# A change to a kernel

A Trainium2 kernel in raw Bass. Each change is traced through the code before it is run; then its result is given, and at the end why.

## The inputs

From the reference program:

~~~python
D_MODEL = 1024
BATCH = 1
SEQ = 1024
DEPTH = 1
HEAD_DIM = 64
BLK = 128
CONV_CH = D_MODEL // 4
CONV_K = 31
SWA_HEADS = 4
SWA_KV_HEADS = 2
SWA_WINDOW = 128
RET_HEADS = 4
RET_QK = 64
RET_V = 128
NSA_HEADS = 4
NSA_CMP_LEN = 32
NSA_CMP_STRIDE = 16
NSA_CMP_HIDDEN = 256
NSA_SLC_LEN = 64
NSA_TOPN = 8
NSA_WINDOW = 512
NSA_FORCE = 1e4
N_EXPERTS = 64
TOP_K = 6
N_GROUPS = 8
TOPK_GROUPS = 4
D_EXPERT = D_MODEL // 4
ROUTE_SCALE = 2.5
MOE_BLK = 128
N_BRANCH = 4
ALPHA = (2 * DEPTH) ** 0.25
BETA = (8 * DEPTH) ** -0.25
LN_EPS = 1e-5
NEG_INF = -1e30
IN_WIDTHS = (
    2 * CONV_CH,
    SWA_HEADS * HEAD_DIM, SWA_KV_HEADS * HEAD_DIM, SWA_KV_HEADS * HEAD_DIM,
    RET_HEADS * RET_QK, RET_HEADS * RET_QK, RET_HEADS * RET_V, RET_HEADS * RET_V,
    NSA_HEADS * HEAD_DIM,
    HEAD_DIM, HEAD_DIM, HEAD_DIM, HEAD_DIM, HEAD_DIM, HEAD_DIM,
    3 * NSA_HEADS,
    N_BRANCH * D_MODEL,
)
kernel_name = 'hybrid_conv_swa_retention_nsa_moe_deepnorm'
~~~

The reference program's inputs, by name, type and shape:

~~~text
x: float32 [1, 1024, 1024]
w_in: float32 [1, 1024, 7308]
conv_dw: float32 [1, 31, 256]
conv_db: float32 [1, 256]
conv_ln_g: float32 [1, 256]
conv_ln_b: float32 [1, 256]
swa_sink: float32 [1, 4]
ret_gn_g: float32 [1, 512]
ret_gn_b: float32 [1, 512]
nsa_pe_k: float32 [1, 32, 64]
nsa_w1_k: float32 [1, 2048, 256]
nsa_w2_k: float32 [1, 256, 64]
nsa_pe_v: float32 [1, 32, 64]
nsa_w1_v: float32 [1, 2048, 256]
nsa_w2_v: float32 [1, 256, 64]
p_conv: float32 [1, 256, 1024]
p_swa: float32 [1, 256, 1024]
p_ret: float32 [1, 512, 1024]
p_nsa: float32 [1, 256, 1024]
w_out: float32 [1, 1024, 1024]
ln1_g: float32 [1, 1024]
ln1_b: float32 [1, 1024]
router_w: float32 [1, 64, 1024]
router_b: float32 [1, 64]
moe_wg: float32 [1, 64, 1024, 256]
moe_wu: float32 [1, 64, 1024, 256]
moe_wd: float32 [1, 64, 256, 1024]
sh_wg: float32 [1, 1024, 256]
sh_wu: float32 [1, 1024, 256]
sh_wd: float32 [1, 256, 1024]
ln2_g: float32 [1, 1024]
ln2_b: float32 [1, 1024]
~~~

## The kernel

This version passes the check below. Parts that the changes do not touch are left out, as marked.

~~~python
from contextlib import ExitStack
import numpy as np
import concourse.bass as bass
from concourse import mybir
F32, F32R, I32, BF16 = mybir.dt.float32, mybir.dt.float32r, mybir.dt.int32, mybir.dt.bfloat16
ALU, ACT, AX = mybir.AluOpType, mybir.ActivationFunctionType, mybir.AxisListType
P = 128
D = 1024
S = 1024
KD = D // P
NT = S // P
HALF = 512
CONV_K, CONV_C = 31, 2
DH = 64
NCMP, CMP_LEN, CMP_STRIDE, CMP_HID = 63, 32, 16, 256
# ... lines 16 to 27 left out
IN_NAMES = ['x', 'w_in', 'conv_dw', 'conv_db', 'conv_ln_g', 'conv_ln_b', 'swa_sink', 'ret_gn_g', 'ret_gn_b',
# ... lines 29 to 33 left out
def constants():
# ... lines 35 to 65 left out
    return {k: np.ascontiguousarray(v, dtype=np.float32) for k, v in out.items()}
def constants_moe():
# ... lines 68 to 80 left out
    return {k: np.ascontiguousarray(v, dtype=np.float32) for k, v in out.items()}
def packed(tables):
    at, offs = 0, {}
    for k, v in tables.items():
# ... lines 85 to 100 left out
    out += gates[9:12]
    out += [('nsa_q', c, one(O_NQ + c * P)) for c in range(2)]
    out += [('kcvc', 0, one(O_KC)), ('kskw', 0, pairs(O_KS, O_KW)),
            ('vsvw', 0, pairs(O_VS, O_VW)), ('gate', 0, one(O_GT))]
    return out + gates[12:]
HID_STEP = 4
CHUNKS = chunk_list()
NCH = len(CHUNKS)
WHERE = {(k, i): c for c, (k, i, _) in enumerate(CHUNKS)}
def attention_pairs():
    swa = [dict(kind='swa', n=n, c=c, heads=(c, c + 2), b0=max(0, n - 1), nb=min(n + 1, 2))
           for n in range(NT) for c in range(2)]
    nsa = []
    for n in range(NT):
        for c in range(2):
            nsa.append(dict(kind='win', n=n, c=c, heads=(2 * c, 2 * c + 1), b0=max(0, n - 4), nb=min(n + 1, 5)))
            nsa.append(dict(kind='sel', n=n, c=c, heads=(2 * c, 2 * c + 1), b0=0, nb=n + 1))
    for p, pr in enumerate(swa + nsa):
        pr['p'] = p
    return swa, nsa
SWA, NSA = attention_pairs()
PAIRS = SWA + NSA
SLOTS = 6
def unit(u):
# ... lines 125 to 132 stand in the diff
            if state['q'] < last:
                items.append(('mm', state['q']))
                state['q'] += 1
    def upto(c):
        adv(max(0, 4 * c - state['q']))
    def fill(kind, *a):
        items.append(('fill', state['fill'], kind, a))
        state['fill'] += 1
    upto(WHERE['ret_q', 0])
    items.append(('conv_h',))
    for k in range(CONV_K):
        items.append(('tap', k))
        adv(2 if k % 3 == 0 else 1)
    adv(2)
    for c in ('conv_mean', 'conv_var', 'conv_out'):
        items.append((c,))
        adv(4)
    def retention(p):
        items.append(('ret_a', p, 0))
        for n in range(NT):
            adv(1)
            if n + 1 < NT:
                items.append(('ret_a', p, n + 1))
            items.append(('ret_b', p, n))
        items.append(('ret_norm', p))
        adv(11)
        for g in range(4):
            fill('ret', p, g)
        items.append(('ret_store', p))
# ... lines 162 to 166 left out
    for g in range(2):
        fill('swa_v', g)
        adv(1)
    def attention(pairs, rate):
        debt = 0.0
        waiting = []
        def product():
            pr, blocks = waiting.pop()
            items.append(('pv', state['pv'], pr['p'], blocks))
            pr['last_pv'] = state['pv']
            state['pv'] += 1
            if pr['c'] == 1 and pr['kind'] != 'win' and blocks[-1] == pr['nb'] - 1:
                items.append(('out', pr['kind'], pr['n']))
        def both(what, k):
            for e in range(2):
                items.append((what, 2 * pairs[k]['p'] + e))
        for k in range(-1, len(pairs) + 1):
            if k + 1 < len(pairs):
                pr = pairs[k + 1]
                if pr['kind'] == 'sel' and pr['c'] == 0:
                    items.append(('sel_table', pr['n']))
                items.append(('score', pr['p']))
# ... lines 189 to 193 left out
            if k >= 1:
                prev = pairs[k - 1]
                groups = [tuple(range(a, min(a + 2, prev['nb']))) for a in range(0, prev['nb'], 2)]
                prev['first_fill'] = state['fill']
                prev['last_fill'] = state['fill'] + len(groups) - 1
                for g, blocks in enumerate(groups):
                    fill('pair', prev['p'], blocks, state['pv'] + len(waiting))
# ... lines 201 to 211 left out
    fill('gate')
    for g in range(2):
        fill('vsvw', g)
    fill('pe')
    adv(9)
    for l in range(0, CMP_LEN, HID_STEP):
        items.append(('hidden', l))
        adv(1)
    items.append(('hidden_t',))
    adv(1)
    items.append(('compress',))
    adv(1)
    for n in range(NT):
        items.append(('cmp_score', n))
        adv(3)
        fill('cmp', n)
    attention(NSA, (last - state['q']) / (len(NSA) - 2))
    adv(last)
    return items
# ... lines 231 to 238 left out
        self.eng, self.sem, self.n = eng, sem, 0
# ... lines 240 to 243 left out
def front(nc, d, c_ap, c_at, yt, gates, y_done, half_merged, wo_in, piece_in, sem, keep):
    with ExitStack() as ctx:
# ... lines 246 to 249 left out
        def const(name):
            at, width = c_at[name]
            return cst[:, at:at + width]
        ident = const('ident')
        x_hi, x_lo = sb('x_hi', [P, KD, S], F32R), sb('x_lo', [P, KD, S], F32R)
        w_hi, w_lo = sb('w_hi', [P, 2, KD, P], F32R), sb('w_lo', [P, 2, KD, P], F32R)
        w_raw = sb('w_raw', [P, 2, KD, P])
# ... lines 257 to 259 left out
        state, o_stats = sb('state', [P, 2, P]), sb('o_stats', [P, 16, 6])
# ... lines 261 to 282 left out
            if len(shape) == 2:
                return ap.rearrange('p (a b) -> p a b', b=shape[1])
            if len(shape) == 3:
                return ap.rearrange('p (a b c) -> p a b c', b=shape[1], c=shape[2])
            return ap
        x_nat = view(reg_a, 0, NT, D)
        conv_gate, conv_h, conv_y = view(reg_b, 0, 2, S), view(reg_b, 2048, 2, S + CONV_K - 1), view(reg_b, 4160, 2, S)
        conv_r = view(reg_b, 2048, S)
        RET = [dict(v=view(r, 0, 2, S), g=view(r, 2048, 2, S), q=view(r, 4096, S), k=view(r, 5120, S),
                    out=view(r, 4096, 2, S), th=view(r, 6144, 2, S)) for r in (reg_a, reg_b)]
        v_n, inner = view(reg_s, 0, 2, 2, P), view(reg_s, 512, 2, 2, P)
        q_xi, k_z = view(reg_s, 1024, 2, P), view(reg_s, 1280, 2, P)
        gn_g, gn_b = view(reg_s, 2048, 4, P), view(reg_s, 2560, 4, P)
        swa_q, swa_k, swa_vt, swa_v = (view(reg_a, 0, 2, S), view(reg_a, 2048, S), view(reg_a, 3072, S),
                                       view(reg_a, 4096, NT, P))
        nsa_q, kcvc, k_slc, k_win = (view(reg_b, 0, 2, S), view(reg_b, 2048, S), view(reg_b, 3072, S),
                                     view(reg_b, 4096, S))
        vsvw_t, vsvw, gate_t = view(reg_b, 5120, S), view(reg_b, 6144, NT, P), view(reg_b, 7168, S)
        w1 = view(reg_a, 0, CMP_LEN, CMP_HID)
        p_cmp_t = view(reg_a, 0, NT, 4, P)
        soft = [view(reg_s, 1024 * i, 1024) for i in range(5)] + [view(reg_a, 7168, 1024)]
        w_t, w_t3, dist_n = view(reg_a, 5120, 2, HALF), view(reg_a, 5120, 2, 4, P), view(reg_a, 6144, 1024)
        hid_n = view(reg_s, 0, 2, CMP_HID)
        z_cmp = view(reg_s, 3072, CMP_LEN, 64)
# ... lines 307 to 312 stand in the diff
        fill_done, fill_out = sem('fill_done'), sem('fill_out')
        dve_order, act_order = sem('dve_order'), sem('act_order')
        taps_done, conv_params = sem('taps_done'), sem('conv_params')
        conv_mean_done, conv_sq, conv_var_done, conv_sd, conv_norm, conv_th, conv_fin = (
            sem('conv_mean_done'), sem('conv_sq'), sem('conv_var_done'), sem('conv_sd'), sem('conv_norm'),
            sem('conv_th'), sem('conv_fin'))
        conv_stored = sem('conv_stored')
        ret_a_done, ret_mid, ret_v_out, ret_b_done, ret_state = (sem('ret_a_done'), sem('ret_mid'), sem('ret_v_out'),
                                                                 sem('ret_b_done'), sem('ret_state'))
        ret_mv, ret_sd, ret_th, ret_fin, ret_stored = (sem('ret_mv'), sem('ret_sd'), sem('ret_th'), sem('ret_fin'),
                                                       sem('ret_stored'))
        score_done, max_done, exp_done, soft_done = (sem('score_done'), sem('max_done'), sem('exp_done'),
                                                     sem('soft_done'))
        pv_done, tile_out = sem('pv_done'), sem('tile_out')
        tile_stored = [sem('tile_stored0'), sem('tile_stored1')]
        w1_in, z_ready, hid_done, hid_out, cmp_done, cmp_out = (sem('w1_in'), sem('z_ready'), sem('hid_done'),
                                                                sem('hid_out'), sem('cmp_done'), sem('cmp_out'))
        cscore_done, cmax_done, cexp_done, csoft_done = (sem('cscore_done'), sem('cmax_done'), sem('cexp_done'),
                                                         sem('csoft_done'))
        keys_copied = sem('keys_copied')
        hid_gelu, hid_t_done = sem('hid_gelu'), sem('hid_t_done')
        eps_ready, state_zero = sem('eps_ready'), sem('state_zero')
        W = work_at
        work = [nc.alloc_sbuf_tensor_at(f'work{i}', [P, KD * S], F32, offset=W + 4 * KD * S * i)[:, :] for i in range(2)]
# ... lines 337 to 348 left out
        PIECES = [(a, b, slice(h * HALF, (h + 1) * HALF)) for h in range(2) for a, b in SPLIT]
# ... lines 350 to 353 left out
        gate_index = {c: g for g, c in enumerate(c for c in range(NCH) if CHUNKS[c][0] == 'merge')}
        FILLS = 1 + max(item[1] for item in SCHEDULE if item[0] == 'fill')
# ... lines 356 to 358 left out
        def home(c, h):
            kind, i, _ = CHUNKS[c]
            cols = slice(h * HALF, (h + 1) * HALF)
            if kind == 'conv_gate':
                return conv_gate[:, i, cols]
            if kind == 'conv_a':
                return conv_h[:, i, CONV_K - 1 + h * HALF:CONV_K - 1 + (h + 1) * HALF]
            if kind in ('ret_q', 'ret_k'):
                return RET[i][kind[-1]][:, cols]
            if kind in ('ret_v', 'ret_g'):
                return RET[i[0]][kind[-1]][:, i[1], cols]
            if kind in ('swa_q', 'nsa_q'):
                return (swa_q if kind == 'swa_q' else nsa_q)[:, i, cols]
            return {'swa_k': swa_k, 'swa_v': swa_vt, 'kcvc': kcvc, 'vsvw': vsvw_t,
                    'gate': gate_t}[kind][:, cols]
        X_PIECES = [(0, 0, 2), (0, 2, 4), (0, 4, 6), (0, 6, 8), (1, 0, 4), (1, 4, 8)]
        def raw_total(c):
            return sum(16 * len(CHUNKS[k][2]) for k in range(c % 2, c + 1, 2))
        @block.sync
        def _(sp):
            at, width = c_at['ident']
            sp.dma_start(ident, c_ap[:, at:at + width]).then_inc(ident_in, 16)
            def load(c):
                for dst, src, width in CHUNKS[c][2]:
# ... lines 383 to 394 stand in the diff
                sp.wait_ge(w_lo_ready, c - 1)
                sp.wait_ge(w_hi_ready, c - 1)
                load(c)
            def weights(j):
                cols = slice(j * P, (j + 1) * P)
                if j == 2:
                    sp.wait_ge(p_lo_first, 1)
                elif j > 2:
                    sp.wait_ge(p_lo_ready, j - 2)
                for (a, b), name in zip(SPLIT, ('p_conv', 'p_swa', 'p_ret', 'p_nsa')):
                    sp.dma_start(p_raw[j % 2][:, a:b, :], d[name][0, :, cols].rearrange('(c p) n -> p c n', p=P)
                                 ).then_inc(p_in[j % 2], 16)
            def gate(j, h):
                if j:
                    sp.wait_ge(half_merged, 2 * j + h - 1)
                sp.dma_start(g_sb[:, h, :, :], gates[j, :, :, h * HALF:(h + 1) * HALF].rearrange('b p s -> p b s')
                             ).then_inc(g_in[h], 16)
            def piece(i):
                a, b, cols = PIECES[i]
                sp.dma_start(y_raw(a, b, cols), yt[a:b, :, cols].rearrange('c p s -> p c s')).then_inc(piece_in[i], 16)
            sp.wait_ge(half_done, 2 * NCH)
            weights(0)
            sp.wait_ge(conv_stored, 16)
            piece(0)
            for i in range(2):
# ... lines 420 to 437 left out
                if j + 1 < KD:
                    weights(j + 1)
                gate(j, 1)
                if 2 <= j < 6:
                    k = 2 * (j - 2)
                    sp.wait_ge(y_lo_ready, 8)
                    sp.dma_start(w_out[:, k:k + 2, :], d['w_out'][0, k * P:(k + 2) * P, :].rearrange('(k p) n -> p k n', p=P)
                                 ).then_inc(wo_in, 16)
        @block.gpsimd
        def _(pool):
            pool.dma_start(conv_n[0:31, :], d['conv_dw'][0]).then_inc(small_in, 16)
            for i, name in enumerate(('conv_db', 'conv_ln_g', 'conv_ln_b')):
                pool.dma_start(conv_n[31 + i:32 + i, :], d[name]).then_inc(small_in, 16)
            pool.dma_start(pe_n[:, 0:64], d['nsa_pe_k'][0]).then_inc(small_in, 16)
            pool.dma_start(pe_n[:, 64:128], d['nsa_pe_v'][0]).then_inc(small_in, 16)
            for i in range(2):
                pool.dma_start(w2k[:, :, 64 * i:64 * i + 64],
                               d['nsa_w2_k'][0].rearrange('(m p) n -> p m n', p=P)).then_inc(small_in, 16)
            pool.dma_start(w2v[:, :, :], d['nsa_w2_v'][0].rearrange('(m p) n -> p m n', p=P)).then_inc(small_in, 16)
            pool.dma_start(sink8[:, :], d['swa_sink'].broadcast_to([P, 4])).then_inc(small_in, 16)
            pool.dma_start(gn_g[:, :, :], d['ret_gn_g'].broadcast_to([P, 512]).rearrange('p (a b) -> p a b', b=P)).then_inc(gn_in, 16)
            pool.dma_start(gn_b[:, :, :], d['ret_gn_b'].broadcast_to([P, 512]).rearrange('p (a b) -> p a b', b=P)).then_inc(gn_in, 16)
            stored = [0, 0]
            def split(c):
# ... lines 462 to 467 stand in the diff
                                   ALU.subtract).then_inc(w_lo_ready, 1)
            for item in SCHEDULE:
                if item[0] == 'mm' and item[1] % 4 == 3 and item[1] // 4 + 2 < NCH:
                    split(item[1] // 4 + 2)
                if item == ('mm', 4 * WHERE['kskw', 0] + 3):
                    pool.wait_ge(half_out, 2 * WHERE['kskw', 0] + 2)
                    pool.dma_start(k_slc[64:128, :], k_slc[0:64, :]).then_inc(keys_copied, 16)
                    pool.dma_start(k_win[0:64, :], k_win[64:128, :]).then_inc(keys_copied, 16)
                if item[0] == 'conv_out':
                    pool.wait_ge(conv_fin, 1)
                    pool.dma_start(yt[0:2].rearrange('c p s -> p c s'), conv_y).then_inc(conv_stored, 16)
                elif item[0] == 'ret_store':
                    pair = item[1]
                    pool.wait_ge(fill_out, 4 * pair + 4)
                    pool.dma_start(yt[4 + 2 * pair:6 + 2 * pair].rearrange('c p s -> p c s'),
                                   RET[pair]['out']).then_inc(ret_stored, 16)
                elif item[0] == 'out':
                    kind, n = item[1:]
                    t = n + NT * (kind != 'swa')
                    pool.wait_ge(tile_out, t + 1)
                    if kind == 'swa':
                        for e in range(2):
                            pool.dma_start(yt[2 + e].rearrange('(c d) s -> d c s', c=2)[:, :, n * P:(n + 1) * P],
                                           out_t[64 * e:64 * e + 64, n % 2]).then_inc(tile_stored[n % 2], 16)
                    else:
                        pool.dma_start(yt[8:10, :, n * P:(n + 1) * P].rearrange('c p s -> p c s'),
                                       out_t[:, n % 2]).then_inc(tile_stored[n % 2], 16)
                    stored[n % 2] += 32 if kind == 'swa' else 16
                    if kind == 'swa' and n == NT - 1:
                        pool.wait_ge(pv_done, SWA[-1]['last_pv'] + 1)
                        for i, name in enumerate(('nsa_w1_k', 'nsa_w1_v')):
                            pool.dma_start(w1[64 * i:64 * i + 64], d[name][0].rearrange('(l e) h -> e l h', e=DH)
                                           ).then_inc(w1_in, 16)
            for i in range(2):
                pool.wait_ge(tile_stored[i], stored[i])
            pool.wait_ge(conv_stored, 16)
            pool.wait_ge(ret_stored, 32)
            for j in range(1, KD):
                pool.wait_ge(p_hi_ready, j)
                pool.tensor_tensor(p_lo[j % 2][:, :, :], p_raw[j % 2][:, :, :], p_hi[j % 2][:, :, :].bitcast(F32),
                                   ALU.subtract).then_inc(p_lo_ready, 1)
        @block.tensor
# ... lines 510 to 520 stand in the diff
                    cols = slice(h * HALF, (h + 1) * HALF)
                    for j, (w, x) in enumerate(((w_hi, x_hi), (w_hi, x_lo), (w_lo, x_hi))):
                        ins = pe.matmul(bank[h][:, :], w[:, c % 2, k, :], x[:, k, cols],
                                        start=(k == 0 and j == 0), stop=(k == KD - 1 and j == 2))
                if part == 1:
                    ins.then_inc(half_done, 1)
            def transposes(pairs_):
                for out, in_, idn in pairs_:
                    ins = pe.transpose(out, in_, idn)
                return ins
            pe.wait_ge(ident_in, 16)
            for item in SCHEDULE:
                what = item[0]
                if what == 'mm':
                    quarter(item[1])
                elif what == 'xt':
                    g = item[1]
                    h, k = g // 8, g % 8
                    for i, piece in enumerate(X_PIECES):
                        if piece[:2] == (h, k):
                            pe.wait_ge(x_in[i], 16)
                    if g >= 4:
                        pe.wait_ge(x_lo_ready, g - 3)
                    transposes([(bank[2 + g % 4][:, j * P:(j + 1) * P], x_nat[:, 4 * h + j, k * P:(k + 1) * P], ident)
                                for j in range(4)]).then_inc(x_t, 1)
# ... lines 546 to 564 left out
                elif what == 'ret_a':
                    pair, n = item[1:]
                    i = NT * pair + n
                    s, R, blk = i % 2, RET[pair], slice(n * P, (n + 1) * P)
# ... lines 569 to 580 left out
                    for e in range(2):
                        rows = slice(64 * e, 64 * e + 64)
# ... lines 583 to 585 left out
                elif what == 'ret_b':
# ... lines 587 to 595 left out
                    pe.matmul(O[:, 0:2 * P], q_xi[:, s, :], state[:, :, :], start=True, stop=False)
                    for e in range(2):
                        pe.matmul(O[:, e * P:(e + 1) * P], inner[:, s, e, :], v_n[:, s, e, :], start=False, stop=e == 1)
                    for e in range(2):
                        rows = slice(64 * e, 64 * e + 64)
                        ins = pe.matmul(O[rows, 2 * P:3 * P], k_z[:, s, rows], v_n[:, s, e, :], start=True, stop=True)
                    ins.then_inc(ret_b_done, 1)
                elif what == 'fill':
                    f, kind, a = item[1:]
                    B = bank[6]
# ... lines 606 to 613 left out
                    elif kind in ('swa_v', 'vsvw'):
                        pe.wait_ge(half_out, 2 * WHERE[kind, 0] + 2)
                        src = swa_vt if kind == 'swa_v' else vsvw_t
                        todo = [(B[:, j * P:(j + 1) * P], src[:, (4 * a[0] + j) * P:(4 * a[0] + j + 1) * P], ident)
# ... lines 618 to 635 left out
                elif what == 'hidden':
# ... lines 637 to 639 left out
                    for l in range(item[1], item[1] + HID_STEP):
                        for kv in range(2):
                            rows = slice(64 * kv, 64 * kv + 64)
# ... lines 643 to 658 left out
                elif what == 'cmp_score':
# ... lines 660 to 663 left out
                    for h in range(4):
                        rows = slice(64 * (h % 2), 64 * (h % 2) + 64)
                        B = bank[2 + 2 * (n % 2) + h % 2]
# ... lines 667 to 669 left out
                elif what == 'score':
# ... lines 671 to 682 left out
                    for at in range(0, L, HALF):
                        w = min(HALF, L - at)
                        for e in range(2):
                            rows = slice(64 * e, 64 * e + 64)
# ... lines 687 to 689 left out
                elif what == 'pv':
# ... lines 691 to 704 left out
                    for j, b in enumerate(blocks):
                        for e in range(2):
                            cols = {'swa': slice(64 * e, 64 * e + 64), 'sel': slice(0, 64), 'win': slice(64, 128)}[kind]
# ... lines 708 to 731 left out
        def _(act):
            order = Order(act, act_order)
            def half(c, h):
                kind, i, _ = CHUNKS[c]
                act.wait_ge(half_done, 2 * c + h + 1)
                if kind == 'merge':
                    m = gate_index[c] * 2 + h
                    if m >= 2:
                        act.wait_ge(gate_stored[m % 2], 16 * (m // 2))
                    order.after(act.activation(gate_out[:, m % 2, :], bank[h][:, :], ACT.Tanh, scale=0.5))
                    act.nop().then_inc(half_out, 1)
                    act.dma_start(gates[i[0], i[1], :, h * HALF:(h + 1) * HALF], gate_out[:, m % 2, :]
                                  ).then_inc(gate_stored[m % 2], 16)
                    return
                if h == 0:
                    if (kind, i) == ('ret_q', 0):
                        act.wait_ge(x_t, 16)
                    if (kind, i) == ('ret_q', 1):
                        act.wait_ge(conv_stored, 16)
                    if (kind, i) == ('swa_q', 0):
                        act.wait_ge(ret_stored, 16)
                    if (kind, i) == ('nsa_q', 0):
                        act.wait_ge(ret_stored, 32)
                if kind == 'kskw':
                    cols = slice(h * HALF, (h + 1) * HALF)
                    act.activation(k_slc[0:64, cols], bank[h][0:64, :], ACT.Copy)
                    act.activation(k_win[64:128, cols], bank[h][64:128, :], ACT.Copy).then_inc(half_out, 1)
                    return
                f, kw = (ACT.Tanh, dict(scale=0.5)) if kind in ('conv_gate', 'gate') else (ACT.Copy, {})
# ... lines 761 to 770 stand in the diff
                    if q % 2 == 1:
                        half(c, h)
                elif what == 'xt':
                    g = item[1]
                    h, k = g // 8, g % 8
                    act.wait_ge(x_t, g + 1)
                    act.activation(x_hi[:, k, h * HALF:(h + 1) * HALF], bank[2 + g % 4][:, :], ACT.Copy
                                   ).then_inc(x_hi_ready, 1)
                elif what == 'conv_var':
                    act.wait_ge(eps_ready, 1)
                    act.wait_ge(conv_var_done, 1)
                    for h in range(2):
                        ins = act.activation(conv_r[:, h * HALF:(h + 1) * HALF], bank[4 + h][:, :], ACT.Sqrt,
                                             bias=eps[:, 0:1])
                    ins.then_inc(conv_sd, 1)
                elif what == 'conv_out':
                    act.wait_ge(conv_norm, 1)
                    act.activation(conv_gate, conv_y, ACT.Tanh).then_inc(conv_th, 1)
                elif what == 'ret_a':
                    pair, n = item[1:]
                    i = NT * pair + n
                    s, T = i % 2, bank[2 + 3 * (i % 2)]
                    act.wait_ge(ret_a_done, i + 1)
                    if i >= 2:
                        act.wait_ge(ret_b_done, i - 1)
                    act.activation(v_n[:, s, :, :], T[:, 0:2 * P], ACT.Copy)
                    act.activation(RET[pair]['g'][:, :, n * P:(n + 1) * P],
                                   T[:, 2 * P:4 * P].rearrange('p (e c) -> p e c', e=2), ACT.Copy).then_inc(ret_v_out, 1)
# ... lines 799 to 804 left out
                elif what == 'fill':
                    f, kind, a = item[1:]
                    B = bank[6]
                    act.wait_ge(fill_done, f + 1)
                    if kind == 'ret':
                        pair, g = a
                        out, src = RET[pair]['out'][:, g // 2, HALF * (g % 2):HALF * (g % 2) + HALF], B[:, :]
                    elif kind in ('swa_v', 'vsvw'):
                        out, src = (swa_v if kind == 'swa_v' else vsvw)[:, 4 * a[0]:4 * a[0] + 4, :], B[:, :]
                    elif kind == 'gate':
                        act.activation(gate_n[:, :, :], B[:, 0:96].rearrange('p (n g) -> p n g', n=NT), ACT.Copy, scale=0.5,
                                       bias=0.5).then_inc(fill_out, 1)
                        continue
                    elif kind == 'pe':
                        out, src = pe_t[:, :], B[:, 0:32]
                    elif kind == 'cmp':
                        if a[0] == 0:
                            act.wait_ge(hid_done, 1)
                        out, src = p_cmp_t[0:NCMP, a[0], :, :], B[0:NCMP, :]
                    else:
# ... lines 825 to 827 left out
                        out, src = w_t[:, i % 2, 0:2 * len(blocks) * P], B[:, 0:2 * len(blocks) * P]
                    act.activation(out, src, ACT.Copy).then_inc(fill_out, 1)
                elif what == 'out':
# ... lines 831 to 836 left out
                    act.activation(out_t[:, n % 2], bank[7][:, 256 * (n % 2):256 * (n % 2) + 256], ACT.Copy
# ... lines 838 to 855 left out
                elif what == 'hidden_t':
                    act.wait_ge(hid_t_done, 1)
                    act.activation(hid[:, :, 0:NCMP],
                                   bank[2][:, 0:256].rearrange('p (j c) -> p j c', j=4)[:, :, 0:NCMP], ACT.Copy
                                   ).then_inc(hid_out, 1)
                elif what == 'compress':
                    act.wait_ge(cmp_done, 1)
                    act.activation(k_cmp[:, 0:NCMP], bank[3][:, 0:NCMP], ACT.Copy)
                    act.activation(v_cmp[0:NCMP, :], bank[4][0:NCMP, 0:DH], ACT.Copy).then_inc(cmp_out, 1)
                elif what == 'cmp_score':
                    n = item[1]
                    act.wait_ge(cmax_done, n + 1)
                    act.activation(cs[:, n % 2, :, :], cs[:, n % 2, :, :], ACT.Exp, scale=0.125).then_inc(cexp_done, 1)
            for i in range(2):
                act.wait_ge(gate_stored[i], 16 * len(gate_index))
            def p_high(j):
                act.wait_ge(p_in[j % 2], 64 * (j // 2 + 1))
                if j >= 2:
                    act.wait_ge(y_done, 8 * (j - 1))
                act.activation(p_hi[j % 2][:, :, :], p_raw[j % 2][:, :, :], ACT.Copy).then_inc(p_hi_ready, 1)
            for i, (a, b, cols) in enumerate(PIECES):
                if i == 0:
                    continue
                act.wait_ge(piece_in[i], 16)
                if i == 4:
                    act.wait_ge(pv_done, ALL_PV)
                act.activation(y_hi[i // 4][:, a:b, :], y_raw(a, b, cols), ACT.Copy).then_inc(y_hi_ready, 1)
            for j in range(1, KD):
                p_high(j)
        @block.vector
        def _(dve):
            order = Order(dve, dve_order)
            dve.memset(eps[:, :], EPS).then_inc(eps_ready, 1)
            dve.memset(state[:, :, :], 0.0).then_inc(state_zero, 1)
# ... lines 890 to 899 stand in the diff
                    h, k = g // 8, g % 8
                    cols = slice(h * HALF, (h + 1) * HALF)
                    dve.wait_ge(x_hi_ready, g + 1)
                    dve.tensor_tensor(x_lo[:, k, cols], bank[2 + g % 4][:, :], x_hi[:, k, cols].bitcast(F32),
                                      ALU.subtract).then_inc(x_lo_ready, 1)
                elif what == 'conv_h':
                    dve.wait_ge(conv_params, 1)
                    order.after(dve.tensor_copy(conv_p[:, :, :], bank[6][:, 0:68].rearrange('p (c k) -> p c k', c=2)))
                    order.after(dve.tensor_scalar(conv_p[:, :, 0:31], conv_p[:, :, 0:31], 0.5, None, ALU.mult))
                    order.after(dve.tensor_scalar(conv_p[:, :, 32:34], conv_p[:, :, 32:34], 0.5, None, ALU.mult))
                    dve.wait_ge(half_out, 2 * WHERE['conv_a', 1] + 2)
                    for c in range(2):
                        body = conv_h[:, c, CONV_K - 1:]
                        order.after(dve.scalar_tensor_tensor(body, conv_gate[:, c, :], 1.0, body, ALU.add, ALU.mult))
                elif what == 'tap':
                    k = item[1]
                    for c in range(2):
                        if k == 0:
                            ins = dve.tensor_scalar(conv_y[:, c, :], conv_h[:, c, 0:S], conv_p[:, c, 0:1],
                                                    conv_p[:, c, 31:32], ALU.mult, ALU.add)
                        else:
                            dve.wait_ge(taps_done, 2 * k - 1 + c)
                            ins = dve.scalar_tensor_tensor(conv_y[:, c, :], conv_h[:, c, k:k + S], conv_p[:, c, k:k + 1],
                                                           conv_y[:, c, :], ALU.mult, ALU.add)
                        ins.then_inc(taps_done, 1)
                elif what == 'conv_mean':
                    dve.wait_ge(conv_mean_done, 1)
                    for h in range(2):
                        cols = slice(h * HALF, (h + 1) * HALF)
                        order.after(dve.tensor_tensor(conv_y[:, :, cols], conv_y[:, :, cols],
                                                      bcast(bank[2 + h][:, :], 1, 2), ALU.subtract))
# ... lines 931 to 943 left out
                elif what == 'ret_a':
# ... lines 945 to 950 left out
                    for e, src in enumerate((K[:, P:2 * P], bank[4 + 3 * s][:, 3 * P:4 * P])):
                        dve.tensor_tensor(inner[:, s, e, :], src,
# ... lines 953 to 958 left out
                elif what == 'ret_b':
# ... lines 960 to 964 left out
                    if n == NT - 1:
                        dve.memset(state[:, :, :], 0.0)
                    else:
                        for e in range(2):
                            rows = slice(64 * e, 64 * e + 64)
                            dve.scalar_tensor_tensor(state[rows, e, :], state[rows, e, :],
# ... lines 971 to 976 left out
                elif what == 'ret_norm':
# ... lines 978 to 988 left out
                    for e in range(2):
                        for n in range(NT):
                            j, blk = e * NT + n, R['v'][:, e, n * P:(n + 1) * P]
                            ins = dve.tensor_scalar(blk, blk, o_mv[:, j, 0:1], o_rstd[:, j:j + 1], ALU.subtract,
# ... lines 993 to 1051 left out
                elif what == 'fill' and item[2] == 'pe':
                    dve.wait_ge(fill_out, item[1] + 1)
                    src = kcvc.rearrange('p (i l) -> p l i', l=CMP_STRIDE)
                    for part in range(2):
                        rows = slice(CMP_STRIDE * part, CMP_STRIDE * (part + 1))
                        dve.tensor_tensor(z_cmp[:, rows, 0:NCMP], src[:, :, part:part + NCMP],
                                          bcast(pe_t[:, rows], 2, NCMP), ALU.add).then_inc(z_ready, 1)
                elif what == 'cmp_score':
# ... lines 1060 to 1066 left out
                    for h in range(4):
                        B = bank[2 + 2 * (n % 2) + h % 2]
# ... lines 1069 to 1072 left out
                    dve.tensor_tensor(t, t, bcast(c_max[:, :], 2, NCMP), ALU.subtract).then_inc(cmax_done, 1)
# ... lines 1074 to 1094 left out
            dve.tensor_tensor(p_lo[0][:, :, :], p_raw[0][:, :, :], p_hi[0][:, :, :].bitcast(F32), ALU.subtract
                              ).then_inc(p_lo_first, 1)
            for i, (a, b, cols) in enumerate(PIECES):
# ... lines 1098 to 1105 left out
                dve.tensor_tensor(y_lo[i // 4][:, a:b, :], y_raw(a, b, cols), y_hi[i // 4][:, a:b, :].bitcast(F32), ALU.subtract
                                  ).then_inc(y_lo_ready, 1)
            for j in range(KD):
                for h in range(2):
                    dve.wait_ge(g_in[h], 16 * (j + 1))
                    cols = slice(h * HALF, (h + 1) * HALF)
# ... lines 1112 to 1123 left out
CMP_FILL = next(item[1] for item in SCHEDULE if item[0] == 'fill' and item[2] == 'cmp')
EARLY_LOADS = 16 * 5
SPLIT = [(0, 2), (2, 4), (4, 8), (8, 10)]
def back(nc, d, c_at, merged, w_out, work, rings_at, half_merged, wo_in, piece_in, consts_moe, x1d, acc, acc_odd, x1, out, sem):
    with ExitStack() as ctx:
# ... lines 1129 to 1143 left out
        def const(name):
            at, width = c_at[name]
            return cst[:, at:at + width]
# ... lines 1147 to 1179 left out
        small = lambda at, width: spare[:, 1536 + at:1536 + at + width]
# ... lines 1181 to 1239 left out
        def _(sp):
# ... lines 1241 to 1329 left out
            for h in range(2):
                cols = slice(h * HALF, (h + 1) * HALF)
# ... lines 1332 to 1407 left out
        def _(pe):
# ... lines 1409 to 1418 left out
            def shared_up(t, part=None):
                s = t % 2
                if t >= 2 and part != 1:
                    pe.wait_ge(s_silu, t - 1)
                for k in range(KD) if part is None else range(4 * part, 4 * part + 4):
                    ins = pe.matmul(bank[s][:, :], turned_x1(t)[:, k, :], (s_gu if t < NU else tail_gu)[:, k, :], start=k == 0,
                                    stop=k == KD - 1)
                if part != 0:
# ... lines 1427 to 1451 left out
            def up(blk, s, e, part):
                if part == 0:
# ... lines 1454 to 1456 left out
                split = part == 1 and not (isinstance(blk, int) and blk == 0)
# ... lines 1458 to 1460 left out
                for k in range(4 * part, 4 * part + 4):
# ... lines 1462 to 1471 left out
                if part == 1:
                    ins.then_inc(gu_blocks, 1)
            def down(b, s):
# ... lines 1475 to 1477 left out
                for h in range(2):
                    cols = slice(h * HALF, (h + 1) * HALF)
# ... lines 1480 to 1587 left out
            for part in range(2):
                up(0, 0, e_first[0], part)
# ... lines 1590 to 1632 left out
        def _(act):
            def turned(blk, s):
# ... lines 1635 to 1637 left out
                act.activation(x_gt[:, s, 0:4, :], bank[4][:, :].rearrange('p (k c) -> p k c', k=4), ACT.Copy)
                act.activation(high[:, s, 4:8, :], bank[5][:, :].rearrange('p (k c) -> p k c', k=4), ACT.Copy
                               ).then_inc(xgt_ready, 1)
            def up_high(slot, j):
                act.activation(up_part(u_hi[:, j, :, :, :]), up_weights(slot, j), ACT.Copy).then_inc(u_hi_ready, 1)
# ... lines 1643 to 1646 left out
            def x1_turned(t):
                act.wait_ge(x1_tr, t + 1)
                for h in range(2):
                    ins = act.activation(turned_x1(t)[:, 4 * h:4 * h + 4, :],
                                         bank[4 + h][:, :].rearrange('p (k c) -> p k c', k=4), ACT.Copy)
# ... lines 1652 to 1655 left out
            def shared_gated(t):
# ... lines 1657 to 1661 left out
                act.activation(u_sb[:, s, :], bank[s][:, FE:2 * FE], ACT.Copy).then_inc(s_silu, 1)
            act.wait_ge(r_tr, 1)
            act.activation(r_t[:, :, :], bank[7][:, :].rearrange('p (k e) -> p k e', e=E), ACT.Copy).then_inc(r_ready, 1)
            act.wait_ge(eps_set, 1)
            for t in range(NT):
                act.wait_ge(x_in[t], 32)
                act.activation(x1_n[:, t, :], x1_n[:, t, :], ACT.Copy, scale=ALPHA).then_inc(xa_ready, 1)
# ... lines 1669 to 1681 left out
            for t in range(NU):
# ... lines 1683 to 1686 left out
                act.activation(hid_t[:, :, :], bank[4][:, 0:2 * P].rearrange('p (j c) -> p j c', j=2), ACT.Copy
# ... lines 1688 to 1690 left out
                act.activation(x1_n[:, NU + t, :], x1_n[:, NU + t, :], ACT.Copy, scale=ALPHA).then_inc(x_scaled, 1)
                if t >= 2:
                    act.wait_ge(acc_in[s], 16 * (t // 2))
                act.activation(s_row[:, s, :], x1_n[:, t, :], ACT.Copy, scale=ALPHA)
                act.wait_ge(s_down, t + 1)
                for h in range(2):
                    ins = act.activation(s_acc[:, s, h * HALF:(h + 1) * HALF], bank[2 + h][:, :], ACT.Copy)
# ... lines 1698 to 1709 left out
            def tail_turned(t):
                act.wait_ge(s_ht, t + 1)
                act.activation(tail_t[:, t % 2, :, :], bank[6 + t % 2][:, 0:2 * P].rearrange(
                    'p (j c) -> p j c', j=2), ACT.Copy).then_inc(s_ht_out, 1)
            def down_high(b, e):
                act.wait_ge(d_landed, e + 1)
                act.wait_ge(d_blocks, b + 2)
                for j in range(2):
                    act.activation(d_hi[:, j, :], w_d[:, bass.ds(e & 3, 1), j, :].rearrange('p a f -> p (a f)'), ACT.Copy
                                   ).then_inc(d_hi_ready, 1)
            def body(b, s, i, ahead1=True, ahead=True):
# ... lines 1721 to 1723 left out
                act.activation(h_hi, bank[6][:, 0:2 * P].rearrange('p (j c) -> p j c', j=2), ACT.Copy
# ... lines 1725 to 1736 left out
                act.activation(y_out[:, s, 0:HALF], bank[2][:, :], ACT.Copy)
                act.activation(y_out[:, s, HALF:D], bank[3][:, :], ACT.Copy).then_inc(y_act, 1)
# ... lines 1739 to 1775 left out
        def _(dve):
# ... lines 1777 to 1781 left out
            def normed1(t):
# ... lines 1783 to 1785 left out
                for h in range(2):
                    cols = slice(h * HALF, (h + 1) * HALF)
# ... lines 1788 to 1796 left out
                X(dve.tensor_scalar(row, row, mv[:, s, 0:1], sd[:, s:s + 1], ALU.subtract, ALU.mult))
# ... lines 1798 to 1822 left out
            def weighed(n):
# ... lines 1824 to 1827 left out
                for part in (3, 4, 5):
                    X(dve.tensor_copy(info[:, n, :, part], gate_w))
                    if part < 5:
                        X(dve.tensor_tensor(gate_w, gate_w, info[:, n, :, part], ALU.subtract))
# ... lines 1832 to 1860 left out
            X(dve.tensor_tensor(ek[:, 1:2], const('row'), ek[:, 1:2], ALU.subtract))
# ... lines 1862 to 1908 left out
            def up_low(blk, slot):
                dve.wait_ge(u_hi_ready, 2 * blk - 1)
                dve.tensor_tensor(up_part(u_lo[0]), up_weights(slot, 0), up_part(u_hi[:, 0, :, :, :]).bitcast(F32),
                                  ALU.subtract).then_inc(u_lo_dve, 1)
                dve.wait_ge(u_hi_ready, 2 * blk)
                dve.tensor_tensor(up_part(u_lo[1]), up_weights(slot, 1), up_part(u_hi[:, 1, :, :, :]).bitcast(F32),
                                  ALU.subtract).then_inc(u_lo_dve, 1)
            def row_low(blk, s):
                dve.wait_ge(xgt_ready, blk + 1)
                dve.tensor_tensor(x_lo[:, :, :], bank[5][:, :].rearrange('p (k c) -> p k c', k=4),
                                  x_hi[:, s, 4:8, :].bitcast(F32), ALU.subtract).then_inc(u_lo_dve, 1)
            def down_low(b, slot):
                for j in range(2):
                    dve.wait_ge(d_hi_ready, 2 * b + j + 1)
                    dve.tensor_tensor(d_lo[:, j, :], w_d[:, bass.ds(slot, 1), j, :].rearrange('p a f -> p (a f)'),
                                      d_hi[:, j, :].bitcast(F32), ALU.subtract).then_inc(d_lo_ready, 1)
                dve.wait_ge(h_hi_ready, b + 1)
                dve.tensor_tensor(h_lo, bank[6][:, 0:2 * P].rearrange('p (j c) -> p j c', j=2), h_hi.bitcast(F32),
                                  ALU.subtract).then_inc(ht_ready, 1)
# ... lines 1928 to 1986 left out
            for t in range(NT):
# ... lines 1988 to 1992 left out
                if t >= NU:
                    dve.wait_ge(s_down, t + 1)
                    for h in range(2):
                        cols = slice(h * HALF, (h + 1) * HALF)
# ... lines 1997 to 2010 left out
            for h in range(2):
                cols = slice(h * HALF, (h + 1) * HALF)
                X(dve.tensor_tensor(rows2[:, NT - 1, cols], rows2[:, NT - 1, cols], g2[:, cols], ALU.mult))
                dve.tensor_tensor(rows2[:, NT - 1, cols], rows2[:, NT - 1, cols], b2[:, cols], ALU.add).then_inc(last_done, 1)
def program(nc, d, consts, c_at, consts_moe, e_at, out):
# ... lines 2016 to 2019 left out
    with ExitStack() as ctx:
        def sem(name):
            return ctx.enter_context(nc.semaphore(name))
        d = dict(d, ident=consts_moe[:, e_at['ident'][0]:e_at['ident'][0] + P])
# ... lines 2024 to 2038 left out
def kernel(**inputs):
# ... lines 2040 to 2045 left out
    aps = {k: nc.dram_tensor(k, v.shape, mybir.dt.from_np(v.dtype), kind='ExternalInput').ap() for k, v in arrays.items()}
# ... lines 2047 to 2050 left out
~~~

## The check

Each version is built for the chip and then run in the instruction-level simulator with its race detector on. The run must end, and the outputs must be finite and agree with the reference within bounds. A version can fail by a data race, a semaphore race, a deadlock, NaN or inf, wrong values, a read of memory that it has not written, or a refusal by the build. The simulator fills memory that was never written with NaN and refuses most reads of bytes that still belong to an earlier tile.

## Change 1, to the kernel above

~~~diff
--- before.py
+++ after.py
@@ -125,8 +125,10 @@
     pr = PAIRS[u // 2]
     return pr, pr['heads'][u % 2]
 def schedule():
-    items = [('xt', g) for g in range(8)] + [('mm', 0), ('mm', 1)] + [('xt', g) for g in range(8, 16)]
-    state = dict(q=2, fill=0, pv=0)
+    items = []
+    for q in range(4):
+        items += [('xt', g) for g in range(4 * q, 4 * q + 4)] + [('mm', q)]
+    state = dict(q=4, fill=0, pv=0)
     last = 4 * NCH
     def adv(n):
         for _ in range(n):
@@ -307,6 +309,7 @@
         ident_in, const_in, x_in, small_in, gn_in = sem('ident_in'), sem('const_in'), [sem(f'x_in{i}') for i in range(6)], sem('small_in'), sem('gn_in')
         w_in_s = [sem(f'w_raw_in{i}') for i in range(2)]
         w_hi_ready, w_lo_ready = sem('w_hi_ready'), sem('w_lo_ready')
+        w_first_in, w_first_hi, w_first_lo = sem('w_first_in'), sem('w_first_hi'), sem('w_first_lo')
         x_t, x_hi_ready, x_lo_ready = sem('x_t'), sem('x_hi_ready'), sem('x_lo_ready')
         half_done, half_out = sem('half_done'), sem('half_out')
         gate_stored = [sem('gate_stored0'), sem('gate_stored1')]
@@ -383,12 +386,20 @@
                     sp.dma_start(w_raw[:, c % 2, :, dst:dst + width],
                                  d['w_in'][0, :, src:src + width].rearrange('(k p) n -> p k n', p=P)
                                  ).then_inc(w_in_s[c % 2], 16)
+            def load_first(part):
+                ks = slice(4 * part, 4 * part + 4)
+                for dst, src, width in CHUNKS[0][2]:
+                    sp.dma_start(w_raw[:, 0, ks, dst:dst + width],
+                                 d['w_in'][0, 512 * part:512 * part + 512, src:src + width].rearrange(
+                                     '(k p) n -> p k n', p=P)).then_inc(w_in_s[0] if part else w_first_in, 16)
             for i, (h, a, b) in enumerate(X_PIECES):
                 sp.dma_start(x_nat[:, 4 * h:4 * h + 4, a * P:b * P],
                              d['x'][0, h * HALF:(h + 1) * HALF, a * P:b * P].rearrange('(n p) d -> p n d', p=P)
                              ).then_inc(x_in[i], 16)
-                if i in (3, 4):
-                    load(i - 3)
+                if i in (1, 3):
+                    load_first(i // 2)
+                if i == 5:
+                    load(1)
             for c in range(2, NCH):
                 if c == 2:
                     sp.dma_start(cst[:, width:], c_ap[:, width:]).then_inc(const_in, 16)
@@ -462,6 +473,8 @@
                 pool.wait_ge(w_in_s[c % 2], raw_total(c))
                 if c >= 2:
                     pool.wait_ge(half_done, 2 * (c - 2) + 2)
+                if c == 2:
+                    pool.wait_ge(w_lo_ready, 2)
                 pool.tensor_copy(w_hi[:, c % 2, :, :], w_raw[:, c % 2, :, :]).then_inc(w_hi_ready, 1)
                 pool.wait_ge(w_hi_ready, c + 1)
                 pool.tensor_tensor(w_lo[:, c % 2, :, :], w_raw[:, c % 2, :, :], w_hi[:, c % 2, :, :].bitcast(F32),
@@ -510,11 +523,14 @@
         def _(pe):
             def quarter(q):
                 c, h, part = q // 4, q // 2 % 2, q % 2
-                if q % 4 == 0:
+                if q == 0:
+                    pe.wait_ge(w_first_hi, 1)
+                    pe.wait_ge(w_first_lo, 1)
+                elif q == 1 or q % 4 == 0:
                     pe.wait_ge(w_hi_ready, c + 1)
                     pe.wait_ge(w_lo_ready, c + 1)
-                if q in (0, 2):
-                    pe.wait_ge(x_lo_ready, 8 if q == 0 else 16)
+                if q < 4:
+                    pe.wait_ge(x_lo_ready, 4 * q + 4)
                 if part == 0 and c >= 1:
                     pe.wait_ge(half_out, 2 * c + h - 1)
                 for k in range(4 * part, 4 * part + 4):
@@ -761,10 +777,15 @@
                 act.activation(home(c, h), bank[h][:, :], f, **kw).then_inc(half_out, 1)
             for item in SCHEDULE:
                 what = item[0]
-                if what == 'xt' and item[1] in (5, 11):
-                    c = item[1] // 8
-                    act.wait_ge(w_in_s[c], raw_total(c))
-                    act.activation(w_hi[:, c, :, :], w_raw[:, c, :, :], ACT.Copy).then_inc(w_hi_ready, 1)
+                if item == ('mm', 0):
+                    act.wait_ge(w_first_in, 16 * len(CHUNKS[0][2]))
+                    act.activation(w_hi[:, 0, 0:4, :], w_raw[:, 0, 0:4, :], ACT.Copy).then_inc(w_first_hi, 1)
+                if item == ('mm', 1):
+                    act.wait_ge(w_in_s[0], raw_total(0))
+                    act.activation(w_hi[:, 0, 4:8, :], w_raw[:, 0, 4:8, :], ACT.Copy).then_inc(w_hi_ready, 1)
+                if item == ('mm', 3):
+                    act.wait_ge(w_in_s[1], raw_total(1))
+                    act.activation(w_hi[:, 1, :, :], w_raw[:, 1, :, :], ACT.Copy).then_inc(w_hi_ready, 1)
                 if what == 'mm':
                     q = item[1]
                     c, h = q // 4, q // 2 % 2
@@ -890,10 +911,17 @@
             order.after(dve.memset(conv_h[:, :, 0:CONV_K - 1], 0.0))
             for item in SCHEDULE:
                 what = item[0]
-                if what == 'xt' and item[1] in (5, 11):
-                    c = item[1] // 8
-                    dve.wait_ge(w_hi_ready, c + 1)
-                    dve.tensor_tensor(w_lo[:, c, :, :], w_raw[:, c, :, :], w_hi[:, c, :, :].bitcast(F32),
+                if item == ('mm', 0):
+                    dve.wait_ge(w_first_hi, 1)
+                    dve.tensor_tensor(w_lo[:, 0, 0:4, :], w_raw[:, 0, 0:4, :], w_hi[:, 0, 0:4, :].bitcast(F32),
+                                      ALU.subtract).then_inc(w_first_lo, 1)
+                if item == ('mm', 1):
+                    dve.wait_ge(w_hi_ready, 1)
+                    dve.tensor_tensor(w_lo[:, 0, 4:8, :], w_raw[:, 0, 4:8, :], w_hi[:, 0, 4:8, :].bitcast(F32),
+                                      ALU.subtract).then_inc(w_lo_ready, 1)
+                if item == ('mm', 3):
+                    dve.wait_ge(w_hi_ready, 2)
+                    dve.tensor_tensor(w_lo[:, 1, :, :], w_raw[:, 1, :, :], w_hi[:, 1, :, :].bitcast(F32),
                                       ALU.subtract).then_inc(w_lo_ready, 1)
                 if what == 'xt':
                     g = item[1]
~~~

### Trace

**1. The diff, hunk by hunk.**
- `schedule()`: items become xt 0-3, mm 0, xt 4-7, mm 1, xt 8-11, mm 2, xt 12-15, mm 3; `q` starts at 4.
- Semaphores: `w_first_in`, `w_first_hi`, `w_first_lo` are new.
- sync: `load_first(part)` replaces `load(0)` with two k-halves; `load(1)` moves after x piece 5.
- gpsimd: `split(2)` gains `wait_ge(w_lo_ready, 2)`.
- tensor: `quarter` has new waits for q = 0, 1, and `x_lo_ready` 4q+4 for q < 4.
- scalar: `w_hi` casts move to mm 0 (k 0:4), mm 1 (k 4:8), mm 3 (chunk 1).
- vector: `w_lo` subtractions move the same way.

**2. Is the set of mm items still complete and in order?** Before, mm 0, 1 were fixed and `q=2`. Now 0..3 are fixed and `q=4`. The next step is `upto(WHERE['ret_q', 0])`, that is `adv(max(0, 4 * c - state['q']))`, and it starts at mm 4. Nothing is skipped or repeated. If ret_q 0 had c = 0 the max gives 0.

**3. Does each early quarter have its x columns?** q=0: h=0, k 0..3, so g 0..3, wait 4. q=1: k 4..7, g 4..7, wait 8. q=2: h=1, k 0..3, g 8..11, wait 12. q=3: g 12..15, wait 16. Each `x_lo_ready` increment follows DVE's wait for `x_hi_ready` g+1, so both halves of the operand exist. The formula 4q+4 is exact in all four.

**4. Piece arrivals.** PE waits `x_in[i]` where (h, k) starts a piece: (0,0), (0,2), (0,4), (0,6), (1,0), (1,4). The g order is still ascending, so every wait comes before the first read of its piece.

**5. Weight loads: shapes and counts.** `load_first(0)` runs at i=1 (1//2=0) and `load_first(1)` at i=3 (3//2=1). The source is 512 rows, `(k p) n -> p k n` with p=128, so [128, 4, width]; the destination `w_raw[:, 0, ks, dst:dst+width]` is [128, 4, width]. Let L be the length of `CHUNKS[0][2]`. Part 0 adds 16L to `w_first_in`, part 1 adds 16L to `w_in_s[0]`. ACT waits for 16L on the first, and for `raw_total(0)` = 16L on the second. Only full counts are waited on, as the Trainium skill's DMA page requires for landed data. No part 0 increment can help meet the part 1 wait, since the semaphores differ. `raw_total(2)` keeps its total as well.

**6. First trips on the engines.** ACT: xt 0-3, wait `w_first_in`, cast k 0:4, `w_first_hi`=1. DVE: xt 0-3, wait `w_first_hi`, subtract, `w_first_lo`=1. PE: xt 0-3, then mm 0 waits both and `x_lo_ready` 4. Then PE xt 4 waits `x_lo_ready` 1, already met. ACT xt 4 waits `x_t` 5, DVE xt 4 waits `x_hi_ready` 5.
At mm 1 ACT casts k 4:8 (`w_hi_ready`=1) before `half(0, 0)` waits `half_done` 1; DVE gives `w_lo_ready`=1; PE takes both. The cast stands before `half` in the item body, so ACT does not block its own producer.
At mm 3 ACT waits `w_in_s[1]`, fed by a sync queue that had no wait before it, casts chunk 1 (`w_hi_ready`=2), and only then waits `half_done` 2 from mm 3, which needs no chunk 1. DVE gives `w_lo_ready`=2. PE mm 4 waits 2 and 2, with `half_out` 1 from `half(0, 0)`. No cycle.

**7. mm 2 and mm 3 have no weight wait.** They read chunk 0 only, k 0:4 and 4:8. PE passed the waits for those at q=0 and q=1, and nothing rewrites them before `half_done` 2. Covered.

**8. Can Pool's `w_hi_ready` increment overtake ACT's second?** Pool splits chunk 2 at mm 3 after `half_done` 2. Now `half_done` 2 may precede ACT's chunk 1 cast, so without more a Pool increment could pass as the second. The added `pool.wait_ge(w_lo_ready, 2)` answers this: DVE's second `w_lo_ready` follows its wait for `w_hi_ready` 2. Pool then makes 3 and waits for `c + 1` = 3. `w_lo_ready` 3 likewise comes after 2. `split(3)` follows in Pool's queue and makes 4.

**9. Reuse of `w_raw[:, 0]` by `load(2)`.** Sync waits `w_lo_ready` 1 and `w_hi_ready` 1. Those cover the k 4:8 reads directly. What of the k 0:4 reads? ACT's is observed by DVE through `w_first_hi`. DVE's own is observed by PE at mm 0 through `w_first_lo`; PE then issues xt 4, whose `x_t` 5 reaches ACT, then `x_hi_ready` 5 reaches DVE, and only later does DVE increment `w_lo_ready`. The chain rests on semaphores, not on queue order. `load(3)` needs 2 and 2, both made after chunk 1's reads.
Waiters on `w_in_s[0]`: ACT's wait for 16L has passed before `w_hi_ready` 1, so `load(2)` increments cannot meet it.

**10. Reuse of `w_hi[:, 0]` and `w_lo[:, 0]` by Pool.** `half_done` 2 covers PE's reads, and `w_lo_ready` 2 covers DVE's reads and writes of both halves, given step 9.

**11. PSUM.** mm 0 leaves the group in bank 0 open while xt 4-7 write banks 2..5. The Trainium skill's PSUM page says `first_mm` clears only its own bank's bits, so the partial sum in bank 0 survives until mm 1. The same holds for bank 1 across xt 12-15. `start` occurs once, at k=0. ACT's early `half(0, 0)` reads bank 0 after `half_done` 1 and PE returns to bank 0 only after `half_out` 1. Banks 2+g%4 keep their `x_lo_ready` g-3 guard, and ACT precedes DVE on each by `x_hi_ready`.

**12. Does an early output land on live `x_nat`?** `x_nat` is in `reg_a`; conv outputs are in `reg_b`. The first chunk written to `reg_a`, ret_q 0, still waits `x_t` 16. The chunk list itself is left out, but `upto` puts the chunks ahead of ret_q 0 before `conv_h` as before, and chunk 0's first half was already written before xt 8-15.

**13. Operand legality.** The halves are [128, 4, 128] slices of the same tensors, all at partition 0, so DVE's two SBUF inputs share a quadrant. Dtypes are unchanged. No SBUF grows. Three semaphores are added; the skill gives 256 per core, and the total cannot be formed from the printed lines.

**14. Left-out places.** Tensor lines 546 to 564 and the chunk list are not visible; the printed items they would key on keep their names and relative order after mm 3.

**15. Weighing.** No fault was found. The riskiest new access is sync's `load(2)` over `w_raw[:, 0, 0:4]`, closed by `sp.wait_ge(w_lo_ready, c - 1)` with the PE round trip of step 9. Next is Pool's increment order, closed by the added `w_lo_ready` 2 wait. The forecast is that this version should pass.

Verdict before the run: it passes the check (chance of passing: 93 in 100).

### Result

The version passed the check. It also gave the right result on a Trainium2 chip.

## Why change 1 passed

A near version failed with a semaphore race:

~~~text
SemaphoreRace: Pool (I-359) increments semaphore 123:w_hi_ready from 2 to 3 and is not ordered after DVE (I-7428)'s wait for it >= 2, which can be met by Activation (I-6078) (incremented it to 2) and also by this update: on hardware the wait may pass after either.
~~~

From that version to this one:

~~~diff
--- before.py
+++ after.py
@@ -474,4 +474,6 @@
                 if c >= 2:
                     pool.wait_ge(half_done, 2 * (c - 2) + 2)
+                if c == 2:
+                    pool.wait_ge(w_lo_ready, 2)
                 pool.tensor_copy(w_hi[:, c % 2, :, :], w_raw[:, c % 2, :, :]).then_inc(w_hi_ready, 1)
                 pool.wait_ge(w_hi_ready, c + 1)
~~~

The weak point is `w_hi_ready`, which ACT raises to 1 and 2 and Pool raises from 3 on. Moving chunk 1's cast to mm 3 means `half_done` 2 no longer implies that DVE has passed `dve.wait_ge(w_hi_ready, 2)`: quarters 2 and 3 read only chunk 0, so PE can finish them while DVE has not yet passed its wait for chunk 1's cast.

In `split(2)` Pool would then be held only by `raw_total(2)` and `pool.wait_ge(half_done, 2 * (c - 2) + 2)`. The sync queue's wait for `w_hi_ready` 1 before `load(2)` says nothing about the second count. The near version lacks exactly `pool.wait_ge(w_lo_ready, 2)`, and its run reports Pool's increment from 2 to 3 as not ordered after DVE's wait for at least 2, which ACT's or Pool's update could meet. On such an order DVE could subtract with an unfinished `w_hi[:, 1]`.

The added wait closes it: `w_lo_ready` reaches 2 only by the DVE subtraction issued after that wait, so Pool's increment follows it. The rule comes from the message: an increment by another engine must be ordered after every wait it could meet, or after the increments which that wait counts.

The reuse of `w_raw[:, 0, 0:4]` is covered separately, by `w_first_lo`, then `x_t` 5, then `x_hi_ready` 5.

The trace in hindsight. The forecast was right. Step 8 decided it: it asked whether Pool's increment could pass for ACT's second and closed that with the added `w_lo_ready` 2 wait, the pair the near version's message names. Recounted: `x_lo_ready` waits 4, 8, 12, 16; `w_first_in` and the part 1 share of `w_in_s[0]` are 16 per entry of `CHUNKS[0][2]` each. The result settles step 13's semaphore total, which could not be formed, and steps 12 and 14, which rested partly on the left-out chunk list and tensor lines.

To carry over. When a cast that feeds a semaphore shared by two engines is moved later, check that the other engine's first increment is still ordered after every wait for the lower count, or after the increments which that wait counts, since a wait that used to imply this may now cover only another chunk.
